# A change to a kernel

A Trainium2 kernel in raw Bass for eight cores. Each change is traced through the code before it is run; then its result is given, and at the end why.

## The inputs

From the reference program:

~~~python
D_MODEL = 1024
BATCH = 8
SEQ = 2048
DEPTH = 2
DEC_BATCH = 128
DEC_SEQ = 1
PAST_LEN = 16384
PAGE_SIZE = 128
N_MIXERS = 2
N_LAYERS_A = (DEPTH + 1) // 2
N_LAYERS_B = DEPTH // 2
D_FF = 2816
CONV_A_WIDTH = 31
CONV_B_WIDTH = 3
RMS_EPS = 1e-6
LN_EPS = 1e-5
FFN_RES_WEIGHT = 0.5
kernel_name = "hybrid_conformer_shortconv_decoder_step"
def setup_inputs(seed: int = 0) -> dict:
    key = jax.random.key(seed)
    ks = iter(jax.random.split(key, 32))
    f32 = jnp.float32
    D = D_MODEL
    def nrm(shape, scale):
        return jax.random.normal(next(ks), shape, f32) * scale
    def gain(shape):
        return 1.0 + 0.02 * jax.random.normal(next(ks), shape, f32)
    return {
        "x_prompt": nrm((BATCH, SEQ, D), 1.0),
        "x_sample": nrm((DEC_BATCH, DEC_SEQ, D), 1.0),
        "state_conv_a": nrm((N_LAYERS_A, DEC_BATCH, CONV_A_WIDTH - 1, D), 1.0),
        "state_conv_b": nrm((N_LAYERS_B, DEC_BATCH, CONV_B_WIDTH - 1, D), 1.0),
        "ffn1_norm": gain((DEPTH, D)),
        "ffn1_w_gate": nrm((DEPTH, D, D_FF), D ** -0.5),
        "ffn1_w_up": nrm((DEPTH, D, D_FF), D ** -0.5),
        "ffn1_w_down": nrm((DEPTH, D_FF, D), D_FF ** -0.5),
        "mix_norm": gain((DEPTH, D)),
        "ffn2_norm": gain((DEPTH, D)),
        "ffn2_w_gate": nrm((DEPTH, D, D_FF), D ** -0.5),
        "ffn2_w_up": nrm((DEPTH, D, D_FF), D ** -0.5),
        "ffn2_w_down": nrm((DEPTH, D_FF, D), D_FF ** -0.5),
        "final_norm": gain((D,)),
        "a_w_pw1": nrm((N_LAYERS_A, D, 2 * D), D ** -0.5),
        "a_b_pw1": nrm((N_LAYERS_A, 2 * D), 0.02),
        "a_w_dw": nrm((N_LAYERS_A, CONV_A_WIDTH, D), CONV_A_WIDTH ** -0.5),
        "a_b_dw": nrm((N_LAYERS_A, D), 0.02),
        "a_ln_g": gain((N_LAYERS_A, D)),
        "a_ln_b": nrm((N_LAYERS_A, D), 0.02),
        "a_w_pw2": nrm((N_LAYERS_A, D, D), D ** -0.5),
        "a_b_pw2": nrm((N_LAYERS_A, D), 0.02),
        "b_w_in": nrm((N_LAYERS_B, D, 3 * D), D ** -0.5),
        "b_w_conv": nrm((N_LAYERS_B, CONV_B_WIDTH, D), CONV_B_WIDTH ** -0.5),
        "b_w_out": nrm((N_LAYERS_B, D, D), D ** -0.5),
    }
~~~

## The kernel

This version passes the check below. Parts that the changes do not touch are left out, as marked.

~~~python
import collections
import contextlib
import numpy as np
import concourse.bass as bass
import concourse.mybir as mybir
from concourse.bass_utils import run_bass_kernel_spmd
F32 = mybir.dt.float32
BF16 = mybir.dt.bfloat16
U8 = mybir.dt.uint8
I16 = mybir.dt.int16
U32 = mybir.dt.uint32
AF = mybir.ActivationFunctionType
# ... lines 13 to 15 left out
D = 1024
DFF = 2816
SEQ = 2048
NSAMP = 16
TT = SEQ + NSAMP
KC = 8
CA_W = 31
CB_W = 3
TILES = [(0, 412), (412, 412), (824, 412), (1236, 412), (1648, 416)]
NT = len(TILES)
# ... lines 26 to 28 left out
FFN_GROUPS = [(0, 6), (6, 8), (14, 8)]
# ... lines 30 to 45 left out
NCONST = 416
PH = 4
# ... lines 48 to 55 left out
NSLOT = 6
SLOT_ELEMS = 2048
HB_W = 2080
O_X = 0
O_XN = O_X + KC * TT * 4
O_HB = O_XN + KC * TT * 2
O_WR = O_HB + KC * HB_W * 2
O_CONST = O_WR + NSLOT * SLOT_ELEMS * 2
O_WQP = O_CONST + NCONST * 4
O_MASK = O_WQP + NG * NTAP * 4
O_ONES = O_MASK + 64
O_ST = O_ONES + 256
O_RS = O_ST + 4096
# ... lines 69 to 78 left out
O_CSB = O_TS + 128
O_QS = O_CSB + 512
O_U = O_S
O_T = O_U + 16384
O_SB = O_T + 8192
# ... lines 84 to 91 stand in the diff
NORMAL_ORDER = [(jj, ti) for jj in range(2) for ti in range(NT)]
FIRST_ORDER = [(0, 0), (0, 1), (1, 0), (1, 1), (0, 2), (1, 2), (0, 3), (1, 3), (0, 4), (1, 4)]
FFN_NORM = [0, 2, 3, 5]
FFN_FIRST_UPDATE = [0, 4, 7, 11]
# ... lines 96 to 98 left out
NORM_GAIN = [C_FFN1N[0], C_MIXN[0], C_FFN2N[0], C_FFN1N[1], C_MIXN[1], C_FFN2N[1], C_FINN]
# ... lines 100 to 103 left out
    def __init__(self, by, name, step=1):
        self.by = by
        self.name = name
        self.step = step
        self.value = {}
        self.place = {}
# ... lines 110 to 113 left out
    def up(self, *key):
        self.total += self.step
        self.clock[self.by] = self.clock.get(self.by, 0) + self.step
        assert self.value.setdefault(key, self.total) == self.total, (self.name, key)
        self.place[key] = self.clock[self.by]
        return self.handle, self.step
    def at(self, *key):
        return self, self.value.get(key, self.step), self.place.get(key, self.step)
# ... lines 122 to 124 left out
    def new(self, *marks):
        out = []
        for mark in marks:
            if mark is None:
                continue
            sig, value, place = mark
            if self.covered.get(sig.by, 0) < place:
                self.covered[sig.by] = place
                out.append((sig.handle, value))
        return out
    def must(self, mark):
        sig, value, place = mark
        self.covered[sig.by] = max(self.covered.get(sig.by, 0), place)
        return sig.handle, value
def weight_units():
    def ffn(f):
        for j0, n in FFN_GROUPS:
# ... lines 142 to 150 left out
    for mp in range(4):
# ... lines 152 to 155 left out
        for kind in "chb":
            yield "bin", kind, cp
    for mp in range(4):
        yield "bout", mp
    yield from ffn(3)
UNITS = list(weight_units())
class Order:
# ... lines 163 to 170 stand in the diff
    def use_banks(self, n):
        self.banks = collections.deque(range(n))
    def bank(self):
        b = self.banks.popleft()
        self.banks.append(b)
        return b
# ... lines 177 to 184 left out
    def queue_norm(self, n, ti, rest=0):
        self.later.append((n, ti, -1))
        for _ in range(rest):
# ... lines 188 to 221 left out
        bank = self.stat()
# ... lines 223 to 239 left out
    def pair_done(self, f, j, last):
        yield "refill", (f, "gate", j - j % 2), last
        yield "refill", (f, "up", j - j % 2), last
    def first_group(self):
# ... lines 244 to 257 left out
        for i, (j, ti) in enumerate(order):
# ... lines 259 to 264 left out
            if i in squares:
                tt, c0 = squares[i]
                for c in range(c0, c0 + 4):
                    yield "square", 0, tt, c
            yield from self.pump(8 if i == 15 else 4)
            if i in sums:
# ... lines 271 to 276 stand in the diff
            for m in range(KC):
                yield (kind,) + key + (m, ti, self.bank())
# ... lines 279 to 283 left out
                elif 0 < ti < NT - 1 and m == 2:
                    self.queue_norm(nxt, ti - 1, 2)
# ... lines 286 to 376 stand in the diff
                yield from self.tiled_final_stage("down", FFN_FIRST_UPDATE[f] + gi, (f, gi))
                for mp in range(4):
                    yield "refill", (f, "down", j0, mp), ("down", f, gi, KC - 1, NT - 1)
# ... lines 380 to 388 left out
        elif c in (5, 7):
            yield "z_mean", i0 + (4 if c == 5 else 6)
        elif c in (6, 8):
# ... lines 392 to 395 left out
        elif c in (3, 4, 6, 8):
# ... lines 397 to 472 left out
        for ti in range(1, NT):
# ... lines 474 to 491 left out
        for mp in range(4):
# ... lines 493 to 499 left out
        for ti in range(NT):
# ... lines 501 to 528 left out
        for mp in range(4):
# ... lines 530 to 534 left out
    for step in Order().whole():
# ... lines 536 to 540 left out
SLOT, FOLLOWS = ring_slots()
# ... lines 542 to 547 left out
def emit(nc, signals):
    def din(name, shape):
        return nc.dram_tensor(name, list(shape), F32, kind="ExternalInput").ap()
    def dout(name, shape):
        return nc.dram_tensor(name, list(shape), F32, kind="ExternalOutput").ap()
# ... lines 553 to 568 left out
    nap = dout("nap", [D, 30])
    nas = dout("nas", [D, NSAMP * 30])
    nbp = dout("nbp", [D, 2])
    nbs = dout("nbs", [D, NSAMP * 2])
# ... lines 573 to 580 left out
    psum = es.enter_context(nc.psum_tensor("ps", [128, 8, 512], F32))
    def view(off, shape, dt):
        isz = 4 if dt in (F32, U32) else 2
        n = int(np.prod(shape))
        v = arena[:, off:off + n * isz].bitcast(dt)
        if len(shape) == 2:
            return v.rearrange("p (a b) -> p a b", a=shape[0])
        if len(shape) == 3:
            return v.rearrange("p (a b c) -> p a b c", a=shape[0], b=shape[1])
        return v
    X = view(O_X, [KC, TT], F32)
    XN = view(O_XN, [KC, TT], BF16)
    HB = view(O_HB, [KC, HB_W], BF16)
# ... lines 594 to 596 left out
    ST = view(O_ST, [2, 512], F32)
# ... lines 598 to 604 stand in the diff
    ACCB3 = view(O_RS + 3072, [512], BF16)
    ACCB = view(O_ACCB, [512], BF16)
# ... lines 607 to 637 left out
    CBB = XN[:, 0:4, 1536:2048]
    CQ = XN[:, 4:8, 1536:2048]
    MV = view(O_SQ + 4096, [2, 512], F32)
# ... lines 641 to 655 stand in the diff
    def signal(by, name, step=1):
        sig = signals.setdefault(name, Signal(by, name, step))
        sig.bind(es.enter_context(nc.semaphore(name)), clock)
        return sig
# ... lines 660 to 665 left out
    unit_in = [landing("unit_in%d" % s) for s in range(NSLOT)]
# ... lines 667 to 670 left out
    nas_out = landing("nas_out")
    states_out = landing("states_out")
# ... lines 673 to 675 left out
    produced = signal("pe", "produced")
    sevened = signal("pe", "sevened")
    downed = signal("pe", "downed")
    norm_summed = signal("pe", "norm_summed")
# ... lines 680 to 689 left out
    logged = signal("act", "logged")
# ... lines 691 to 696 stand in the diff
    mean_squared = signal("act", "mean_squared")
# ... lines 698 to 700 left out
    tap2_done = signal("act", "tap2_done")
# ... lines 702 to 709 stand in the diff
    taps_cast = signal("dve", "taps_cast")
# ... lines 711 to 724 left out
    weight_summed = signal("pool", "weight_summed")
# ... lines 726 to 728 left out
    def slot_view(u):
        rows = dict(FFN_GROUPS)[u[2]] if len(u) == 4 else KC
        return WR[:, SLOT[u], 0:rows * 256].rearrange("p (a b) -> p a b", a=rows)
# ... lines 732 to 746 left out
        r0, rows = u[2], dict(FFN_GROUPS)[u[2]]
# ... lines 748 to 750 left out
    def x_before(upd, m, ti):
        return updated.at(upd - 1, m, ti) if upd > 0 else x_piece(ti, m)
    def x_of_norm(n, ti, c):
        for upd, after in NORM_AFTER_UPDATE.items():
# ... lines 755 to 758 left out
        t0, w = TILES[ti]
# ... lines 760 to 797 left out
    def tensor(e):
        waits = Waits()
        new, must = waits.new, waits.must
        freed = {}
        def group(b, w, terms, done, onto=False):
            for k, (lhs, rhs, marks) in enumerate(terms):
                early = new(*marks)
                for x in early[:-1]:
                    e.wait_ge(*x)
                mm = e.matmul(psum[:, b, 0:w], lhs, rhs, start=(k == 0 and not onto), stop=(k == len(terms) - 1),
                              skip_group_check=onto)
                for x in early[-1:]:
                    mm._wait_ge(*x)
            if done is not None:
                mm.then_inc(*done)
# ... lines 813 to 817 left out
        def unit_mark(unit, half=1):
            if unit in UNITS[0:2] and half == 0:
                return half_in[UNITS.index(unit)].at(0)
            return unit_in[SLOT[unit]].at(unit)
        for x in new(ones_set.at(0)):
            e.wait_ge(*x)
        for what, *a in Order().whole():
# ... lines 825 to 849 left out
            elif what == "products":
                f, j, ti, bg, bu = a
                w = TILES[ti][1]
                ug, uu = (f, "gate", j - j % 2), (f, "up", j - j % 2)
                group(bg, w, xn_terms(ug, j % 2, FFN_NORM[f], ti, [unit_mark(ug, j % 2), freed.get(bg)]), None)
                group(bu, w, xn_terms(uu, j % 2, FFN_NORM[f], ti, [unit_mark(uu, j % 2), freed.get(bu)]), produced.up(f, j, ti))
# ... lines 856 to 897 stand in the diff
                j0, n = FFN_GROUPS[gi]
                ud = (f, "down", j0, m // 2)
                wv = slot_view(ud)
                first = [freed.get(b), gated.at(f, j0 + n - 2, ti), gated.at(f, j0 + n - 1, ti), unit_mark(ud)]
# ... lines 902 to 999 left out
    def scalar(e):
        waits = Waits()
        new, must = waits.new, waits.must
# ... lines 1003 to 1011 left out
        for what, *a in Order().whole():
# ... lines 1013 to 1077 left out
            elif what == "norm_apply":
# ... lines 1079 to 1084 left out
                if split_norm(n, ti) and c == KC - 1:
# ... lines 1086 to 1088 left out
                    e.dma_start(out=ydst[:, c - 1:c + 1, t0:t0 + w], in_=X[:, c - 1:c + 1, t0:t0 + w]).then_inc(*stored.up("y", ti, c))
            elif what == "gate":
                f, j, ti, bg, bu, s = a
                w = TILES[ti][1]
                for x in new(st_freed[s]):
                    e.wait_ge(*x)
                e.activation(out=ST[:, s, 0:w], in_=psum[:, bg, 0:w], func=AF.Silu)._wait_ge(
# ... lines 1096 to 1116 stand in the diff
            elif what == "pw1":
                c, ti, ba, bg, s = a
# ... lines 1119 to 1121 left out
                e.activation(out=ST[:, s, 0:w], in_=psum[:, bg, 0:w], func=AF.Sigmoid, bias=ccol(C_BPW1 + 8 + c), scale=1.0)._wait_ge(
# ... lines 1123 to 1200 left out
    def vector(e):
        waits = Waits()
        new, must = waits.new, waits.must
# ... lines 1204 to 1206 left out
        for what, *a in Order().whole():
            if what == "in_squares":
                squares_read = in_summed.at(a[0])
            elif what == "norm_apply":
# ... lines 1211 to 1217 left out
                if split_norm(n, ti):
                    both = psum[:, bank[0]:bank[1] + 1:bank[1] - bank[0], 0:w // 2]
                    of_x = X[:, c, t0:t0 + w].rearrange("p (h t) -> p h t", h=2)
                    for h0, h1 in ((0, 1), (1, 2)) if c == 2 else ((0, 2),):
                        done = e.scalar_tensor_tensor(out=of_x[:, h0:h1, :], in0=of_x[:, h0:h1, :], scalar=ccol(NORM_GAIN[n] + c),
                                                      in1=both[:, h0:h1, :], op0=ALU.mult, op1=ALU.mult)._wait_ge(
                            *must(rooted.at("rms", n, ti, h1 - 1)))
                    done.then_inc(*applied.up(n, ti, c))
                    continue
                e.scalar_tensor_tensor(out=dst[:, c, t0:t0 + w], in0=X[:, c, t0:t0 + w], scalar=ccol(NORM_GAIN[n] + c),
                                       in1=root_of(n, ti, bank), op0=ALU.mult, op1=ALU.mult)._wait_ge(
                    *must(rooted.at("rms", n, ti))).then_inc(*applied.up(n, ti, c))
            elif what == "gate":
                f, j, ti, bg, bu, s = a
                t0, w = TILES[ti]
# ... lines 1233 to 1283 stand in the diff
                    *must(silued.at(f, j + m, ti))).then_inc(*gated.up(f, j + m, ti))
            elif what == "down":
                f, gi, m, ti, b = a
                t0, w = TILES[ti]
                upd = FFN_FIRST_UPDATE[f] + gi
                for x in new(x_before(upd, m, ti)):
                    e.wait_ge(*x)
                if split_norm(NORM_AFTER_UPDATE.get(upd), ti) and m == KC - 1:
                    for h, cols in enumerate(halves(ti)):
                        xh = X[:, m, t0 + cols.start:t0 + cols.stop]
                        e.scalar_tensor_tensor(out=xh, in0=psum[:, b, cols], scalar=0.5, in1=xh, op0=ALU.mult, op1=ALU.add)._wait_ge(
# ... lines 1295 to 1430 left out
            elif what == "bout":
# ... lines 1432 to 1435 left out
                e.tensor_tensor(out=X[:, m, t0:t0 + w], in0=psum[:, b, 0:w], in1=X[:, m, t0:t0 + w], op=ALU.add)._wait_ge(
                    *must(bouted.at(m, ti))).then_inc(*updated.up(BOUT_UPDATE, m, ti))
    def gpsimd(e):
        waits = Waits()
        new, must = waits.new, waits.must
        tile_added = None
# ... lines 1442 to 1448 stand in the diff
            e.wait_ge(*x)
        for half in range(2):
            if half:
                load_x(e, 1)
            for v in range(2):
                c0 = half * 128
                e.dma_start(out=slot_view(UNITS[v])[:, :, c0:c0 + 128], in_=unit_source(UNITS[v])[:, :, c0:c0 + 128]).then_inc(
                    *(unit_in[v].up(UNITS[v]) if half else half_in[v].up(0)))
        for ti in range(2, NT):
# ... lines 1458 to 1460 left out
        for what, *a in Order().whole():
# ... lines 1462 to 1484 left out
            elif what == "norm_apply":
                n, ti, c, bank = a
                if on_pool(n, ti, c):
# ... lines 1488 to 1490 left out
                    e.tensor_tensor(out=X[:, c, t0:t0 + w], in0=X[:, c, t0:t0 + w], in1=pool_root(ti),
                                    op=ALU.mult).then_inc(*pool_applied.up(n, ti, c))
# ... lines 1493 to 1495 left out
            elif what == "refill":
                unit, last = a
                if unit in FOLLOWS:
                    for x in new(behind[last[0]].at(*last[1:])):
# ... lines 1500 to 1531 stand in the diff
                for x in new(evicted.at(i), ln_read[r]):
# ... lines 1533 to 1535 left out
                e.tensor_tensor(out=CQ[:, r, :], in0=cslot(i), in1=cslot(i), op=ALU.mult).then_inc(*ln_squared.up(i))
# ... lines 1537 to 1544 left out
        new = waits.new
# ... lines 1546 to 1707 left out
~~~

## The check

Each version is built for the chip and then run in the instruction-level simulator with its race detector on. The run must end, and the outputs must be finite and agree with the reference within bounds. A version can fail by a data race, a semaphore race, a deadlock, NaN or inf, wrong values, a read of memory that it has not written, or a refusal by the build. The simulator fills memory that was never written with NaN and refuses most reads of bytes that still belong to an earlier tile.

## Change 1, to the kernel above

~~~diff
--- before.py
+++ after.py
@@ -84,8 +84,8 @@
 NPAIR = 2
 TW = TILES[0][1]
 O_TSUM = O_S
-O_WSUM = O_TSUM + NPAIR * 3 * 4 * TW * 2
-O_ACCB = max(O_SB + 4096, O_QS + 512, O_WSUM + 12 * 1024)
+O_WSUM = O_TSUM + NPAIR * 4 * 4 * TW * 2
+O_ACCB = max(O_SB + 4096, O_QS + 512, O_WSUM + 4 * 1024)
 ARENA = O_ACCB + 1024
 X_PIECES = [4, 2, 2, 1, 1]
 SUM_AT = 3
@@ -163,8 +163,10 @@
     def __init__(self):
         self.use_banks(6)
         self.next_stat = 0
-        self.next_set = 0
-        self.sum_set = {}
+        self.sums_ahead = collections.deque()
+        self.sum_place = {}
+        self.made = set()
+        self.aside = collections.deque()
         self.next_st = 0
         self.later = collections.deque()
         self.sum_bank = {}
@@ -271,6 +273,9 @@
                 self.queue_norm(0, sums[i])
             if (j, ti) in ((1, 4), (3, 4), (5, 4)):
                 yield from self.pair_done(0, j, ("products", 0, j, ti))
+                yield from self.next_sums()
+        self.h_sums(0, 0, 0)
+        self.h_sums(0, 0, 1)
     def tiled_final_stage(self, kind, upd, key):
         nxt = NORM_AFTER_UPDATE[upd]
         for ti in range(NT):
@@ -286,91 +291,158 @@
                 elif ti == NT - 1 and m == 1:
                     self.queue_norm(nxt, ti - 1, 1)
         self.queue_norm(nxt, NT - 1)
-    def weight_sums(self, f, j):
-        self.sum_set[f, j] = self.next_set
-        self.next_set ^= 1
-        yield "weight_sums", f, j, self.sum_set[f, j]
-    def seven_products(self, f, j, p):
+    def plain_pair(self, f, j):
+        return j < (6 if f == 0 else 2)
+    def start_sums(self, f):
+        assert not self.sums_ahead
+        self.nsum = 0
+        for gi, (j0, n) in enumerate(FFN_GROUPS):
+            for j in range(j0, j0 + n, 2):
+                if not self.plain_pair(f, j):
+                    self.sums_ahead.extend([(f, "gate", j), (f, "up", j)])
+            if gi < len(FFN_GROUPS) - 1:
+                self.sums_ahead.extend((f, "down", j0, mp) for mp in range(4))
+    def next_sums(self):
+        if self.sums_ahead:
+            unit = self.sums_ahead.popleft()
+            self.sum_place[unit] = self.nsum % 3
+            self.nsum += 1
+            yield "weight_sums", unit, self.sum_place[unit], self.nsum == 3
+    def x_sums(self, f, gi, p, which):
+        for i in which:
+            self.aside.append(("x_sum", f, gi, p, i))
+    def h_sums(self, f, gi, p):
+        for i in (3, 1, 2, 4):
+            self.aside.append(("h_sum", f, gi, p, i))
+    def spare(self, n):
+        for _ in range(n):
+            if self.aside:
+                self.made.add(self.aside[0])
+                yield self.aside.popleft()
+    def seven(self, i, unit, banks, gi, p):
+        f = unit[0]
+        if i in (1, 5, 6, 7, 4):
+            kind = "h_sum" if unit[1] == "down" else "x_sum"
+            for need in {5: [1], 6: [2], 7: [3], 4: [4]}.get(i, []):
+                assert (kind, f, 0 if kind == "x_sum" and need in (1, 3) else gi, p, need) in self.made
+        yield "seven", i, unit, banks, gi, p, self.sum_place[unit]
+    def seven_products(self, f, j, p, release=False):
+        gi = sum(j >= j0 for j0, _ in FFN_GROUPS) - 1
         ga, gb, ua, ub, gc, uc = [self.banks.popleft() for _ in range(6)]
         self.banks.extend((gb, ub, ga, gc, ua, uc))
-        g = "gate", (ga, gb, gc)
-        u = "up", (ua, ub, uc)
-        key = f, j, p, self.sum_set[f, j]
-        yield ("seven", 1) + g + key
-        yield ("first_copy",) + g + key
-        yield ("seven", 2) + g + key
-        yield ("sum11",) + g + key
-        yield ("seven", 1) + u + key
-        yield ("first_copy",) + u + key
-        yield ("seven", 2) + u + key
-        yield ("sum11",) + u + key
+        g = "gate", (ga, gb, gc), f, j, p
+        u = "up", (ua, ub, uc), f, j, p
+        ug = (f, "gate", j), (ga, gb, gc), gi, p
+        uu = (f, "up", j), (ua, ub, uc), gi, p
+        key = f, j, p
+        yield from self.seven(1, *ug)
+        yield ("first_copy",) + g
+        yield from self.seven(2, *ug)
+        yield ("sum11",) + g
+        yield from self.seven(1, *uu)
+        yield ("first_copy",) + u
+        yield from self.seven(2, *uu)
+        yield ("sum11",) + u
         yield ("quarter", 0, 0, gb, ub, 0) + key
-        yield ("seven", 6) + g + key
-        yield ("second_copy",) + g + key
-        yield ("seven", 5) + g + key
-        yield ("seven", 6) + u + key
-        yield ("second_copy",) + u + key
-        yield ("seven", 7) + g + key
-        yield ("third_copy",) + g + key
-        yield ("sum22",) + g + key
-        yield ("seven", 5) + u + key
-        yield ("seven", 7) + u + key
-        yield ("third_copy",) + u + key
-        yield ("sum22",) + u + key
+        yield from self.spare(1)
+        yield from self.seven(6, *ug)
+        yield ("second_copy",) + g
+        yield from self.seven(5, *ug)
+        yield from self.seven(6, *uu)
+        yield ("second_copy",) + u
+        yield from self.seven(7, *ug)
+        yield ("third_copy",) + g
+        yield ("sum22",) + g
+        yield from self.seven(5, *uu)
+        yield from self.seven(7, *uu)
+        yield ("third_copy",) + u
+        yield ("sum22",) + u
         yield ("quarter", 1, 1, gb, ub, 1) + key
-        yield ("seven", 4) + g + key
+        yield from self.spare(1)
+        yield from self.seven(4, *ug)
         yield ("quarter_silu", 1, 0, ga, ua, 0) + key
-        yield ("seven", 3) + g + key
-        yield ("sum12",) + g + key
+        yield from self.seven(3, *ug)
+        yield ("sum12",) + g
         yield ("quarter_silu", 0, 1, gc, uc, 1) + key
-        yield ("seven", 4) + u + key
+        if release:
+            yield from self.next_sums()
+        yield from self.seven(4, *uu)
         yield ("quarter_gate", 1, 0, ga, ua, 0) + key
-        yield ("seven", 3) + u + key
-        yield ("sum12",) + u + key
+        yield from self.seven(3, *uu)
+        yield ("sum12",) + u
         yield ("quarter_gate", 0, 1, gc, uc, 1) + key
+        yield from self.spare(1)
+        if release:
+            yield from self.next_sums()
+    def seven_downs(self, f, gi, mp):
+        a0, b0, a1, b1, c0, c1 = [self.banks.popleft() for _ in range(6)]
+        self.banks.extend((b0, b1, c0, a0, c1, a1))
+        banks = (a0, b0, c0), (a1, b1, c1)
+        unit = f, "down", FFN_GROUPS[gi][0], mp
+        last = gi, mp, banks
+        for i, p, after in ((1, 0, "clone"), (1, 1, "clone"), (5, 0, "22c"), (2, 0, "11"), (6, 0, "12a"), (5, 1, "22c"), (2, 1, "11"),
+                            (6, 1, "12a"), (7, 0, "22a"), (3, 0, "12c"), (7, 1, "22a"), (4, 0, "21"), (3, 1, "12c"), (4, 1, "21")):
+            yield from self.seven(i, unit, banks[p], gi, p)
+            yield "down_clone" if after == "clone" else "down_add", unit, gi, mp, p, banks[p], after
+            if mp == 3:
+                if i == 6:
+                    self.x_sums(f, gi + 1, p, (2,))
+                if i == 4:
+                    self.x_sums(f, gi + 1, p, (4,))
+            if (i, p) in ((6, 1), (3, 0), (4, 0), (4, 1)):
+                yield from self.spare(1)
     def ffn(self, f, hold=3):
         rate = 4 if f == 1 else 2
+        self.start_sums(f)
         for gi, (j0, n) in enumerate(FFN_GROUPS):
+            last = gi == len(FFN_GROUPS) - 1
             if f == 0 and gi == 0:
                 yield from self.first_group()
             for j in range(j0, j0 + n, 2):
                 if f == 0 and gi == 0:
                     continue
-                if j + 2 < j0 + n:
-                    yield from self.weight_sums(f, j + 2)
                 if j == 0:
+                    yield from self.next_sums()
+                    yield from self.next_sums()
                     for it, (jj, ti) in enumerate(FIRST_ORDER):
                         item = yield from self.products(f, jj, ti)
                         yield from self.gate(item)
                         yield from self.pump(rate if it < hold else max(rate, 3), hold=it < hold)
-                        if 4 <= it < 8:
-                            yield "column_sum", f, 0, it - 4
+                        if it == 3:
+                            self.x_sums(f, 0, 0, (3, 1, 2, 4))
+                        yield from self.spare(1)
                     yield from self.pair_done(f, j + 1, ("products", f, j + 1, NT - 1))
+                    yield from self.next_sums()
+                    self.x_sums(f, 0, 1, (3, 1, 2, 4))
                     continue
                 yield from self.seven_products(f, j, 0)
                 if j > 2:
-                    yield from self.seven_products(f, j, 1)
+                    if not last and j + 2 == j0 + n:
+                        self.h_sums(f, gi, 0)
+                    yield from self.seven_products(f, j, 1, release=True)
+                    if not last and j + 2 == j0 + n:
+                        self.h_sums(f, gi, 1)
                 for jj in range(2):
                     item = yield from self.products(f, j + jj, NT - 1)
                     yield from self.gate(item)
-                    if j == 2:
-                        yield "column_sum", f, 1, 2 * jj
-                        yield "column_sum", f, 1, 2 * jj + 1
+                    yield from self.spare(3)
                 if j == 2:
-                    yield from self.seven_products(f, j, 1)
-                    yield from self.pair_done(f, j, ("seven", f, j, 1, "up", 3))
+                    yield from self.seven_products(f, j, 1, release=True)
+                    yield from self.pair_done(f, j, ("seven", (f, "up", j), 1, 3))
                 else:
                     yield from self.pair_done(f, j, ("products", f, j + 1, NT - 1))
-            if gi < len(FFN_GROUPS) - 1:
-                for m in range(KC):
-                    if m == 4:
-                        yield from self.weight_sums(f, j0 + n)
-                    for ti in range(NT):
-                        yield "down", f, gi, m, ti, self.bank()
-                    if f == 0 and gi == 0:
-                        yield "column_sum", 0, m // 4, m % 4
-                    if m % 2 == 1:
-                        yield "refill", (f, "down", j0, m // 2), ("down", f, gi, m, NT - 1)
+            if not last:
+                yield from self.spare(8)
+                for mp in range(4):
+                    yield from self.seven_downs(f, gi, mp)
+                    for m in (2 * mp, 2 * mp + 1):
+                        yield "down", f, gi, m, NT - 1, self.bank()
+                        yield from self.spare(1)
+                        if f == 0 and gi == 0 and m < 4:
+                            self.x_sums(0, 0, m // 2, ((3, 1)[m % 2],))
+                    yield from self.next_sums()
+                    yield "refill", (f, "down", j0, mp), ("down", f, gi, 2 * mp + 1, NT - 1)
+                yield from self.spare(8)
             else:
                 if f == 0:
                     yield ("taps_load",)
@@ -598,7 +670,7 @@
     RS = view(O_RS, [2, 512], F32)
     SQ = view(O_SQ, [KC, 512], BF16)
     SQF = view(O_SQ, [4, 512], F32)
-    TSUM = view(O_TSUM, [NPAIR * 3 * 4, TW], BF16)
+    TSUM = view(O_TSUM, [NPAIR * 4 * 4, TW], BF16)
     SQA = view(O_HB + 4 * HB_W * 2, [7, 512], F32)
     SQ0 = view(O_CB, [8, 512], F32)
     ACCB0 = view(O_HB + 4 * HB_W * 2 + 14336, [512], BF16)
@@ -641,15 +713,21 @@
     ID32 = CONST[:, C_ID32:C_ID32 + 32]
     WDW = CONST[:, C_WDW:C_WDW + KC * CA_W].rearrange("p (c k) -> p c k", c=KC)
     WCB = CONST[:, C_WCB:C_WCB + KC * CB_W].rearrange("p (c k) -> p c k", c=KC)
-    def weight_sum(s, kind, i):
-        n = s * 8 + (0 if kind == "gate" else 4) + i
-        return view(O_WQP + n * 1024 if n < 4 else O_WSUM + (n - 4) * 1024, [4, 128], BF16)
-    def column_sum(p, i):
+    def weight_sum(place, i, rows=4):
+        off = (O_WQP, O_WSUM, O_RS)[place] + i * 1024
+        return view(off, [rows, 128], BF16)
+    def pair_of_tiles(p):
+        return [slice(TILES[ti][0], TILES[ti][0] + TW) for ti in (2 * p, 2 * p + 1)]
+    def x_sum(p, i):
         if i == 1:
-            t0, w = TILES[2 * p + 1]
-            return XN[:, 0:4, t0:t0 + w]
-        n = (p * 3 + {2: 0, 3: 1, 4: 2}[i]) * 4
+            return XN[:, 0:4, pair_of_tiles(p)[1]]
+        n = (p * 4 + {3: 0, 2: 1, 4: 2}[i]) * 4
         return TSUM[:, n:n + 4, :]
+    def h_sum(p, i, rows):
+        if i == 1:
+            return HB[:, 0:rows, pair_of_tiles(p)[1]]
+        n = (p * 4 + {2: 1, 4: 2, 3: 3}[i]) * 4
+        return TSUM[:, n:n + rows, :]
     def ccol(c0, n=1):
         return CONST[:, c0:c0 + n]
     clock = {}
@@ -691,6 +769,7 @@
     rooted = signal("act", "rooted")
     silued = signal("act", "silued")
     copied = signal("act", "copied")
+    cloned = signal("act", "cloned")
     sigmoided = signal("act", "sigmoided")
     state_shifted = signal("act", "state_shifted")
     evicted = signal("act", "evicted")
@@ -702,8 +781,10 @@
     ones_set = signal("dve", "ones_set")
     applied = signal("dve", "applied")
     gated = signal("dve", "gated")
-    column_summed = signal("dve", "column_summed")
+    x_summed = signal("dve", "x_summed")
+    h_summed = signal("dve", "h_summed")
     quarter_summed = signal("dve", "quarter_summed")
+    part_added = signal("dve", "part_added")
     last_updated = signal("dve", "last_updated")
     updated = signal("dve", "updated")
     v_zeroed = signal("dve", "v_zeroed")
@@ -856,42 +937,61 @@
                 freed[bg] = silued.at(f, j, ti)
                 freed[bu] = gated.at(f, j, ti)
             elif what == "seven":
-                i, kind, (ba, bb, bc), f, j, p, s = a
-                n0, n1 = (slice(TILES[ti][0], TILES[ti][0] + TW) for ti in (2 * p, 2 * p + 1))
-                wv = slot_view((f, kind, j))
-                q = f, j, p, kind
+                i, unit, (ba, bb, bc), gi, p, place = a
+                f, kind, j = unit[:3]
+                n0, n1 = pair_of_tiles(p)
+                wv = slot_view(unit)
+                if kind == "down":
+                    r = dict(FFN_GROUPS)[j] // 2
+                    of = HB
+                    summed_at = [None] + [h_summed.at(f, gi, p, t) for t in range(1, 5)]
+                    columns = [None] + [h_sum(p, t, r) for t in range(1, 5)]
+                    ready = {2: [cloned.at(unit, p)], 6: [cloned.at(unit, p)], 7: [part_added.at(unit, p, "12a")],
+                             4: [part_added.at(unit, p, "22a")], 3: [part_added.at(unit, p, "22c")]}.get(i, [])
+                else:
+                    r = 4
+                    of = XN
+                    summed_at = [None] + [x_summed.at(f, 0 if t in (1, 3) else gi, p, t) for t in range(1, 5)]
+                    columns = [None] + [x_sum(p, t) for t in range(1, 5)]
+                    q = f, j, p, kind
+                    ready = {6: [copied.at(*q, 1)], 7: [copied.at(*q, 2)], 4: [copied.at(*q, 3)], 3: [quarter_summed.at(*q, 22)]}.get(i, [])
                 if i == 1:
-                    b, left, right = ba, wv[:, 0:4, 0:128], XN[:, 0:4, n0]
-                    marks = [unit_mark((f, kind, j)), freed.get(ba)]
+                    b, left, right = ba, wv[:, 0:r, 0:128], of[:, 0:r, n0]
+                    marks = [unit_mark(unit), freed.get(ba)]
+                    if kind == "down":
+                        n = dict(FFN_GROUPS)[j]
+                        marks += [freed.get(bb), gated.at(f, j + n - 2, 2 * p), gated.at(f, j + n - 1, 2 * p)]
                 elif i == 2:
-                    b, left, right = bb, wv[:, 4:8, 0:128], XN[:, 4:8, n0]
-                    marks = [freed.get(bb)]
+                    b, left, right = bb, wv[:, r:2 * r, 0:128], of[:, r:2 * r, n0]
+                    marks = [] if kind == "down" else [freed.get(bb)]
                 elif i == 3:
-                    b, left, right = bc, weight_sum(s, kind, 3), XN[:, 4:8, n1]
-                    marks = [weight_summed.at(f, j, kind, 3), quarter_summed.at(*q, 22)]
+                    b, left, right = bc, weight_sum(place, 3, r), of[:, r:2 * r, n1]
+                    marks = [weight_summed.at(unit, 3)]
                 elif i == 4:
-                    b, left, right = ba, wv[:, 4:8, 128:256], column_sum(p, 4)
-                    marks = [column_summed.at(f, p, 4), copied.at(*q, 3)]
+                    b, left, right = ba, wv[:, r:2 * r, 128:256], columns[4]
+                    marks = [summed_at[4]]
                 elif i == 5:
-                    b, left, right = bc, weight_sum(s, kind, 0), column_sum(p, 1)
-                    marks = [weight_summed.at(f, j, kind, 0), column_summed.at(f, p, 1), freed.get(bc)]
+                    b, left, right = bc, weight_sum(place, 0, r), columns[1]
+                    marks = [weight_summed.at(unit, 0), summed_at[1], freed.get(bc)]
                 elif i == 6:
-                    b, left, right = ba, weight_sum(s, kind, 1), column_sum(p, 2)
-                    marks = [weight_summed.at(f, j, kind, 1), column_summed.at(f, p, 2), copied.at(*q, 1)]
+                    b, left, right = ba, weight_sum(place, 1, r), columns[2]
+                    marks = [weight_summed.at(unit, 1), summed_at[2]]
                 else:
-                    b, left, right = ba, weight_sum(s, kind, 2), column_sum(p, 3)
-                    marks = [weight_summed.at(f, j, kind, 2), column_summed.at(f, p, 3), copied.at(*q, 2)]
-                group(b, TW, [(left[:, k, :], right[:, k, :], marks if k == 0 else []) for k in range(4)],
-                      sevened.up(*q, i), onto=i in (3, 4, 6, 7))
-                if i == 3:
-                    if kind == "gate":
-                        freed[ba] = silued.at(f, j + 1, 2 * p)
-                        freed[bb] = silued.at(f, j + 1, 2 * p + 1)
-                        freed[bc] = silued.at(f, j, 2 * p + 1)
-                    else:
-                        freed[ba] = gated.at(f, j + 1, 2 * p)
-                        freed[bb] = gated.at(f, j + 1, 2 * p + 1)
-                        freed[bc] = gated.at(f, j, 2 * p + 1)
+                    b, left, right = ba, weight_sum(place, 2, r), columns[3]
+                    marks = [weight_summed.at(unit, 2), summed_at[3]]
+                group(b, TW, [(left[:, k, :], right[:, k, :], marks + ready if k == 0 else []) for k in range(r)],
+                      sevened.up(unit, p, i), onto=i in (3, 4, 6, 7) or kind == "down" and i == 2)
+                if kind == "down":
+                    upd = FFN_FIRST_UPDATE[f] + gi
+                    m = 2 * unit[3]
+                    freed[ba] = updated.at(upd, m + 1, 2 * p)
+                    freed[bb] = updated.at(upd, m, 2 * p)
+                    freed[bc] = updated.at(upd, m, 2 * p + 1)
+                elif i == 3:
+                    by = silued if kind == "gate" else gated
+                    freed[ba] = by.at(f, j + 1, 2 * p)
+                    freed[bb] = by.at(f, j + 1, 2 * p + 1)
+                    freed[bc] = by.at(f, j, 2 * p + 1)
             elif what == "down":
                 f, gi, m, ti, b = a
                 t0, w = TILES[ti]
@@ -1096,21 +1196,25 @@
                     *must(produced.at(f, j, ti))).then_inc(*silued.up(f, j, ti))
                 st_freed[s] = gated.at(f, j, ti)
             elif what in ("first_copy", "second_copy", "third_copy"):
-                kind, (ba, bb, bc), f, j, p, s = a
+                kind, (ba, bb, bc), f, j, p = a
                 q = f, j, p, kind
                 row = (0 if kind == "gate" else 1) + (2 if what == "second_copy" else 0)
                 i, n = {"first_copy": (1, 1), "second_copy": (6, 2), "third_copy": (7, 3)}[what]
                 for x in new(tile_added, copy_read[row]):
                     e.wait_ge(*x)
                 e.activation(out=SQF[:, row, 0:TW], in_=psum[:, ba, 0:TW], func=AF.Copy)._wait_ge(
-                    *must(sevened.at(*q, i))).then_inc(*copied.up(*q, n))
+                    *must(sevened.at((f, kind, j), p, i))).then_inc(*copied.up(*q, n))
                 copy_read[row] = quarter_summed.at(*q, {1: 11, 2: 12, 3: 22}[n])
+            elif what == "down_clone":
+                unit, gi, mp, p, (ba, bb, bc), after = a
+                e.activation(out=psum[:, bb, 0:TW], in_=psum[:, ba, 0:TW], func=AF.Copy)._wait_ge(
+                    *must(sevened.at(unit, p, 1))).then_inc(*cloned.up(unit, p))
             elif what in ("quarter", "quarter_silu"):
-                m, n, bg, bu, s, f, j, p, _ = a
+                m, n, bg, bu, s, f, j, p = a
                 ti = 2 * p + n
                 for x in new(st_freed[s]):
                     e.wait_ge(*x)
-                ready = sevened.at(f, j, p, "gate", 4) if (m, n) == (1, 0) else quarter_summed.at(f, j, p, "gate", 10 * m + n + 11)
+                ready = sevened.at((f, "gate", j), p, 4) if (m, n) == (1, 0) else quarter_summed.at(f, j, p, "gate", 10 * m + n + 11)
                 e.activation(out=ST[:, s, 0:TW], in_=psum[:, bg, 0:TW], func=AF.Silu)._wait_ge(
                     *must(ready)).then_inc(*silued.up(f, j + m, ti))
                 st_freed[s] = gated.at(f, j + m, ti)
@@ -1233,51 +1337,85 @@
                 jj = j - max(j0 for j0, _ in FFN_GROUPS if j0 <= j)
                 e.tensor_tensor(out=HB[:, jj, t0:t0 + w], in0=ST[:, s, 0:w], in1=psum[:, bu, 0:w], op=ALU.mult)._wait_ge(
                     *must(silued.at(f, j, ti))).then_inc(*gated.up(f, j, ti))
-            elif what == "column_sum":
-                f, p, step = a
-                n0, n1 = (slice(TILES[ti][0], TILES[ti][0] + TW) for ti in (2 * p, 2 * p + 1))
-                last = 5 if f == 0 else 1
-                if step == 0:
-                    if f == 1:
-                        for x in new(nas_out.at(KC - 1), states_out.at("nap")):
-                            e.wait_ge(*x)
-                    if f == 3:
-                        for x in new(states_out.at("nbs")):
-                            e.wait_ge(*x)
-                    e.tensor_tensor(out=column_sum(p, 3), in0=XN[:, 4:8, n1], in1=XN[:, 0:4, n1],
-                                    op=ALU.subtract).then_inc(*column_summed.up(f, p, 3))
-                elif step == 1:
-                    for x in new(produced.at(f, last, 2 * p + 1)):
-                        e.wait_ge(*x)
-                    e.tensor_tensor(out=column_sum(p, 1), in0=XN[:, 0:4, n1], in1=XN[:, 0:4, n0],
-                                    op=ALU.subtract)._wait_ge(*must(column_summed.at(f, p, 3))).then_inc(*column_summed.up(f, p, 1))
-                elif step == 2:
-                    e.tensor_tensor(out=column_sum(p, 2), in0=XN[:, 4:8, n1], in1=column_sum(p, 1),
-                                    op=ALU.subtract)._wait_ge(*must(column_summed.at(f, p, 1))).then_inc(*column_summed.up(f, p, 2))
-                else:
-                    e.tensor_tensor(out=column_sum(p, 4), in0=XN[:, 4:8, n0], in1=column_sum(p, 2),
-                                    op=ALU.subtract)._wait_ge(*must(column_summed.at(f, p, 2))).then_inc(*column_summed.up(f, p, 4))
+            elif what == "x_sum":
+                f, gi, p, i = a
+                n0, n1 = pair_of_tiles(p)
+                if i == 3 and f == 1:
+                    for x in new(nas_out.at(KC - 1), states_out.at("nap")):
+                        e.wait_ge(*x)
+                if i == 3 and f == 3:
+                    for x in new(states_out.at("nbs")):
+                        e.wait_ge(*x)
+                if i == 1:
+                    for x in new(produced.at(f, 5 if f == 0 else 1, 2 * p + 1), x_summed.at(f, 0, p, 3)):
+                        e.wait_ge(*x)
+                if gi > 0:
+                    for x in new(sevened.at((f, "down", FFN_GROUPS[gi - 1][0], 3), p, 6 if i == 2 else 4)):
+                        e.wait_ge(*x)
+                if i in (2, 4):
+                    for x in new(x_summed.at(f, 0, p, 1) if i == 2 else x_summed.at(f, gi, p, 2)):
+                        e.wait_ge(*x)
+                one, two = {1: (XN[:, 0:4, n1], XN[:, 0:4, n0]), 2: (XN[:, 4:8, n1], x_sum(p, 1)),
+                            3: (XN[:, 4:8, n1], XN[:, 0:4, n1]), 4: (XN[:, 4:8, n0], x_sum(p, 2))}[i]
+                e.tensor_tensor(out=x_sum(p, i), in0=one, in1=two, op=ALU.subtract).then_inc(*x_summed.up(f, gi, p, i))
+            elif what == "h_sum":
+                f, gi, p, i = a
+                j0, n = FFN_GROUPS[gi]
+                r = n // 2
+                n0, n1 = pair_of_tiles(p)
+                if i == 3:
+                    for x in new(gated.at(f, j0 + n - 2, 2 * p + 1), gated.at(f, j0 + n - 1, 2 * p + 1),
+                                 sevened.at((f, "down", FFN_GROUPS[gi - 1][0], 3), p, 7) if gi else None):
+                        e.wait_ge(*x)
+                elif i == 1:
+                    for x in new(gated.at(f, j0 + n - 1, 2 * p), h_summed.at(f, gi, p, 3)):
+                        e.wait_ge(*x)
+                elif (f, gi) != (0, 0):
+                    for x in new(sevened.at((f, "up", j0 + n - 2), p, 6 if i == 2 else 4)):
+                        e.wait_ge(*x)
+                if i in (2, 4):
+                    for x in new(h_summed.at(f, gi, p, 1 if i == 2 else 2)):
+                        e.wait_ge(*x)
+                one, two = {1: (HB[:, 0:r, n1], HB[:, 0:r, n0]), 2: (HB[:, r:n, n1], h_sum(p, 1, r)),
+                            3: (HB[:, r:n, n1], HB[:, 0:r, n1]), 4: (HB[:, r:n, n0], h_sum(p, 2, r))}[i]
+                e.tensor_tensor(out=h_sum(p, i, r), in0=one, in1=two, op=ALU.subtract).then_inc(*h_summed.up(f, gi, p, i))
+            elif what == "down_add":
+                unit, gi, mp, p, (ba, bb, bc), part = a
+                f = unit[0]
+                upd = FFN_FIRST_UPDATE[f] + gi
+                m = 2 * mp + (1 if part in ("21", "22a", "22c") else 0)
+                ti = 2 * p + (0 if part in ("11", "21") else 1)
+                b = {"11": bb, "22c": bc, "12c": bc}.get(part, ba)
+                ready = sevened.at(unit, p, {"11": 2, "22c": 5, "12c": 3, "12a": 6, "22a": 7, "21": 4}[part])
+                before = {"12c": part_added.at(unit, p, "12a"), "22a": part_added.at(unit, p, "22c")}.get(part, x_before(upd, m, ti))
+                done = [part_added.up(unit, p, part)] if part in ("12a", "22c") else [updated.up(upd, m, ti)]
+                t0 = TILES[ti][0]
+                for x in new(before):
+                    e.wait_ge(*x)
+                e.scalar_tensor_tensor(out=X[:, m, t0:t0 + TW], in0=psum[:, b, 0:TW], scalar=0.5, in1=X[:, m, t0:t0 + TW],
+                                       op0=ALU.mult, op1=ALU.add)._wait_ge(*must(ready)).then_inc(*done[0])
             elif what in ("sum11", "sum22", "sum12"):
-                kind, (ba, bb, bc), f, j, p, s = a
+                kind, (ba, bb, bc), f, j, p = a
                 q = f, j, p, kind
+                unit = f, kind, j
                 row = (0 if kind == "gate" else 1) + (2 if what == "sum12" else 0)
                 if what == "sum11":
-                    out, other, ready, mark, n = bb, bb, sevened.at(*q, 2), copied.at(*q, 1), 11
+                    out, other, ready, mark, n = bb, bb, sevened.at(unit, p, 2), copied.at(*q, 1), 11
                 elif what == "sum22":
                     out, other, ready, n = bb, bc, copied.at(*q, 3), 22
                     mark = (silued if kind == "gate" else gated).at(f, j, 2 * p)
                 else:
-                    out, other, ready, mark, n = bc, bc, sevened.at(*q, 3), copied.at(*q, 2), 12
+                    out, other, ready, mark, n = bc, bc, sevened.at(unit, p, 3), copied.at(*q, 2), 12
                 for x in new(mark):
                     e.wait_ge(*x)
                 e.tensor_tensor(out=psum[:, out, 0:TW], in0=SQF[:, row, 0:TW], in1=psum[:, other, 0:TW],
                                 op=ALU.add)._wait_ge(*must(ready)).then_inc(*quarter_summed.up(*q, n))
             elif what in ("quarter", "quarter_gate"):
-                m, n, bg, bu, s, f, j, p, _ = a
+                m, n, bg, bu, s, f, j, p = a
                 ti = 2 * p + n
                 t0 = TILES[ti][0]
                 jj = j + m - max(j0 for j0, _ in FFN_GROUPS if j0 <= j)
-                up = sevened.at(f, j, p, "up", 4) if (m, n) == (1, 0) else quarter_summed.at(f, j, p, "up", 10 * m + n + 11)
+                up = sevened.at((f, "up", j), p, 4) if (m, n) == (1, 0) else quarter_summed.at(f, j, p, "up", 10 * m + n + 11)
                 for x in new(up):
                     e.wait_ge(*x)
                 e.tensor_tensor(out=HB[:, jj, t0:t0 + TW], in0=ST[:, s, 0:TW], in1=psum[:, bu, 0:TW], op=ALU.mult)._wait_ge(
@@ -1442,7 +1580,7 @@
         acc_read = {}
         count = collections.Counter()
         ln_read = [None] * 4
-        set_read = [None] * 2
+        place_read = [None] * 3
         def load_unit(u):
             e.dma_start(out=slot_view(u), in_=unit_source(u)).then_inc(*unit_in[SLOT[u]].up(u))
         for x in new(x_in[0, 0].at(0)):
@@ -1500,32 +1638,31 @@
                         e.wait_ge(*x)
                     load_unit(FOLLOWS[unit])
             elif what == "weight_sums":
-                f, j, s = a
-                if f == 1 and j == 2:
+                unit, place, first_there = a
+                f, kind, j = unit[:3]
+                if unit == (1, "gate", 2):
                     for x in new(nas_out.at(KC - 1), states_out.at("nap")):
                         e.wait_ge(*x)
-                if f == 3 and j == 2:
+                if unit == (3, "gate", 2):
                     for x in new(states_out.at("nbs")):
                         e.wait_ge(*x)
-                for x in new(set_read[s]):
-                    e.wait_ge(*x)
-                for first in range(2):
-                    for kind in ("gate", "up"):
-                        wv = slot_view((f, kind, j))
-                        for x in new(unit_in[SLOT[f, kind, j]].at((f, kind, j))):
-                            e.wait_ge(*x)
-                        s0, s1, s2, s3 = (weight_sum(s, kind, i) for i in range(4))
-                        a11, a21 = wv[:, 0:4, 0:128], wv[:, 0:4, 128:256]
-                        a12, a22 = wv[:, 4:8, 0:128], wv[:, 4:8, 128:256]
-                        if first == 0:
-                            e.tensor_tensor(out=s0, in0=a21, in1=a22, op=ALU.add).then_inc(*weight_summed.up(f, j, kind, 0))
-                            e.tensor_tensor(out=s2, in0=a11, in1=a21, op=ALU.subtract).then_inc(*weight_summed.up(f, j, kind, 2))
-                        else:
-                            e.tensor_tensor(out=s1, in0=s0, in1=a11, op=ALU.subtract)._wait_ge(
-                                *must(weight_summed.at(f, j, kind, 0))).then_inc(*weight_summed.up(f, j, kind, 1))
-                            e.tensor_tensor(out=s3, in0=a12, in1=s1, op=ALU.subtract)._wait_ge(
-                                *must(weight_summed.at(f, j, kind, 1))).then_inc(*weight_summed.up(f, j, kind, 3))
-                set_read[s] = sevened.at(f, j, 1, "up", 3)
+                if first_there:
+                    for x in new(rooted.at("rms", FFN_NORM[f], NT - 1), norm_summed.at(0, 3)):
+                        e.wait_ge(*x)
+                for x in new(place_read[place], unit_in[SLOT[unit]].at(unit)):
+                    e.wait_ge(*x)
+                r = dict(FFN_GROUPS)[j] // 2 if kind == "down" else 4
+                wv = slot_view(unit)
+                s0, s1, s2, s3 = (weight_sum(place, i, r) for i in range(4))
+                a11, a21 = wv[:, 0:r, 0:128], wv[:, 0:r, 128:256]
+                a12, a22 = wv[:, r:2 * r, 0:128], wv[:, r:2 * r, 128:256]
+                e.tensor_tensor(out=s0, in0=a21, in1=a22, op=ALU.add).then_inc(*weight_summed.up(unit, 0))
+                e.tensor_tensor(out=s2, in0=a11, in1=a21, op=ALU.subtract).then_inc(*weight_summed.up(unit, 2))
+                e.tensor_tensor(out=s1, in0=s0, in1=a11, op=ALU.subtract)._wait_ge(
+                    *must(weight_summed.at(unit, 0))).then_inc(*weight_summed.up(unit, 1))
+                e.tensor_tensor(out=s3, in0=a12, in1=s1, op=ALU.subtract)._wait_ge(
+                    *must(weight_summed.at(unit, 1))).then_inc(*weight_summed.up(unit, 3))
+                place_read[place] = sevened.at(unit, 1, 3)
             elif what == "ln_square":
                 (i,) = a
                 r = i % 4
~~~

### Trace

1. Hunks in order.
- Layout: `O_TSUM` now holds 4 sums per pair, `O_WSUM` shrinks to 4 KiB, `ARENA` follows.
- `Order.__init__`: queues `sums_ahead`, `aside`; set `made`; dict `sum_place`.
- `first_group`: calls `next_sums` and queues eight `h_sum` steps.
- Order of the FFN: weight sums per unit in three places, `seven_downs` with banks (a0,b0,c0),(a1,b1,c1), and plain `down` only for the last tile.
- Views: `TSUM`, `weight_sum(place, i, rows)`, `x_sum`, `h_sum`.
- Signals: `cloned` (act); `x_summed`, `h_summed`, `part_added` (dve).
- PE: `seven` serves gate, up and down, and rewrites `freed`.
- ACT: `down_clone`, PSUM bank to PSUM bank; signal keys change.
- DVE: `x_sum`, `h_sum`, `down_add`.
- Pool: `weight_sums` for one unit, with `place_read`.

2. Space. `TSUM` takes 2·4·4·412·2 = 26368 bytes and the weight sums 4096, so the end is O_S + 30464. Before it was 19776 + 12288 = 32064. The region shrinks, and `h_sum(p, 3, 4)` ends at row 32 of 32. Closed.

3. Are weight sums made before they are used? `SLOT` units in f=0 enter `sums_ahead` as down(0) ×4, then eight gate/up units, then down(6) ×4, then eight more: 24. The first group pops three, at its three `pair_done` calls. `seven_downs` for mp=0..2 uses those three, and mp=3 uses the one popped after mp=0. After four downs seven are popped, so gate and up of j=6 (units 4 and 5) exist. For f=1 the calls are 2+1 before j=2, and units 0 and 1 are gate and up of j=2. `sum_place[unit]` raises no KeyError in these trips, and with 27 calls for 24 units in f=0 `assert not self.sums_ahead` holds at the next `start_sums`.

4. Do the `made` assertions hold at the first `seven_downs`? `first_group` queues `h_sums(0,0,0)` and `h_sums(0,0,1)`, eight entries. `yield from self.spare(8)` drains all of them before mp=0. The check for i=5 needs `("h_sum", 0, 0, p, 1)`, which is present. The build gets past this.

5. Accumulating onto a cloned bank. `down_clone` copies `psum[:, ba, 0:TW]` into `psum[:, bb, 0:TW]`, and product 2 follows with `onto` true, so without a start flag. The Trainium skill's PSUM page states that ScalarE writes do not change the written-bits, and that a matmul without `first_mm` adds where the bit is set. Are the bits of bb set over columns 0:412? The six banks rotate through products of width 412 or 416 in the first group, each writing all 128 partitions of its columns. The bits are set, so the product adds. The copy is legal: ScalarE reads and writes PSUM, with a 4-byte dtype.

6. Ordering of the clone. Product 1 carries `marks += [freed.get(bb), ...]`, so bb is drained before product 1 is issued, and ACT waits `sevened.at(unit, p, 1)`. Product 2 and product 6 wait `cloned.at(unit, p)`, so bb is complete and ba has been read before either is altered. Closed.

7. Bank release for the down products. The end of the PE branch reads:
`if kind == "down":` ... `freed[ba] = updated.at(upd, m + 1, 2 * p)`, `freed[bb] = updated.at(upd, m, 2 * p)`, `freed[bc] = updated.at(upd, m, 2 * p + 1)`, then `elif i == 3:`.
The `i == 3` condition guards only gate and up. For down the three assignments run after every product, product 1 included. Does any later product of the same unit and p look `freed` up? Product 5 does: `marks = [weight_summed.at(unit, 0), summed_at[1], freed.get(bc)]`.

8. First trip: f=0, gi=0, mp=0, upd = 0. The list starts (1,0), (1,1), (5,0). At (1,0), after the matmuls, `freed[c0] = updated.at(0, 0, 1)`. At (1,1), `freed[c1] = updated.at(0, 0, 3)`. At (5,0) `freed.get(c0)` is therefore `updated.at(0, 0, 1)`, the update that this same unit will make, rather than the release by the bank's previous user.

9. Who increments `updated` for (0, 0, 1)? In `down_add`, m = 2·mp + 0 and ti = 2p + 1 with a part outside `("12a", "22c")` leaves only `"12c"`. Its `ready` is `sevened.at(unit, p, 3)`. Product (3,0) stands tenth in the `seven_downs` list, after (5,0). PE issues its stream in order, and the wait sits on the first matmul of product 5, so product 3 cannot start until that wait passes. The cycle is: product 5 waits for update 12c, 12c waits for product 3, product 3 is behind product 5.

10. Can `Waits.new` drop that wait? It drops a mark only if `covered[sig.by]` has reached its place. `updated` belongs to "dve", and its place is that of the 12c add. PE has so far waited on DVE marks such as `gated` and old releases, all placed earlier in the DVE order. The other marks of product 5 are `weight_summed` (pool) and `h_summed` 1, also earlier. The wait is emitted.

11. Could `at` return the weak default instead? `at` falls back to `self.step` for keys not yet counted. The PE code already needs forward marks from engines emitted later, such as `gated.at(f, j, ti)` in `freed`, and `signals.setdefault` keeps signals across calls of `emit`. The lines calling `emit` are left out, but a passing kernel with such forward marks needs the real values. The wait then carries the true count.

12. Is there an escape through DVE? DVE executes `down_add` in order: "22c" for p=0 waits `sevened` 5, which never comes, so 12c is not reached either. ACT and Pool cannot raise `updated` of tile 1 for that piece; the key is counted once by DVE.

13. Remaining places, briefly. Place 2 overlays `RS`; its first use waits `rooted.at("rms", FFN_NORM[f], NT - 1)`. Place 0 overlays the tap region, whose wait is left out. `h_sum` 3 waits both last `gated` marks of tile 2p+1. In `x_sum`, i=2 for gi>0 waits the last `sevened` 6 of the down products that read the same `TSUM` rows. Nothing found here comes before step 9.

14. Weighing. The self-wait of product 5 holds on every schedule and is met at the first down unit of the first FFN, before any output is written. Steps 3 and 4 show that the order generation reaches it without an assertion. The forecast is a deadlock: PE stands at product 5 on c0, DVE at the add 22c, and the other engines follow.

Verdict before the run: it deadlocks (chance of passing: 4 in 100).

### Result

The version deadlocked.

~~~text
DeadlockException: Deadlock detected!
simulate(): machine quiescent with 47 timeline(s) still parked — deadlock:
  core 0 I-13881: parked on SemWait { wait: SyncWait { sync_type: semaphore, id: 145, ant_name: Some("sevened"), wait_mode: sem_ge_imm, wait_value: Some(15), wait_reg: None }, receive_overhead_ns: 8 }
  core 0 I-16058: parked on SemWait { wait: SyncWait { sync_type: semaphore, id: 145, ant_name: Some("sevened"), wait_mode: sem_ge_imm, wait_value: Some(3), wait_reg: None }, receive_overhead_ns: 7 }
  core 0 I-19211: parked on SemWait { wait: SyncWait { sync_type: semaphore, id: 145, ant_name: Some("sevened"), wait_mode: sem_ge_imm, wait_value: Some(13), wait_reg: None }, receive_overhead_ns: 8 }
  core 0 I-20872: parked on SemWait { wait: SyncWait { sync_type: semaphore, id: 144, ant_name: Some("produced"), wait_mode: sem_ge_imm, wait_value: Some(46), wait_reg: None }, receive_overhead_ns: 0 }
[cut]
~~~

## Trying a fix

Steps 7 to 9 found it: `sevened` 3 is product (5, 0), awaited by add 22c; 13 is (3, 1), 15 the next unit's first. Release belongs after product 4. Product 4 also waits on `part_added` "22a", never raised; that add raises `updated` of m + 1, tile 2p + 1.

~~~diff
--- before.py
+++ after.py
@@ -948,5 +948,6 @@
                     columns = [None] + [h_sum(p, t, r) for t in range(1, 5)]
                     ready = {2: [cloned.at(unit, p)], 6: [cloned.at(unit, p)], 7: [part_added.at(unit, p, "12a")],
-                             4: [part_added.at(unit, p, "22a")], 3: [part_added.at(unit, p, "22c")]}.get(i, [])
+                             4: [updated.at(FFN_FIRST_UPDATE[f] + gi, 2 * unit[3] + 1, 2 * p + 1)],
+                             3: [part_added.at(unit, p, "22c")]}.get(i, [])
                 else:
                     r = 4
@@ -982,5 +983,5 @@
                 group(b, TW, [(left[:, k, :], right[:, k, :], marks + ready if k == 0 else []) for k in range(r)],
                       sevened.up(unit, p, i), onto=i in (3, 4, 6, 7) or kind == "down" and i == 2)
-                if kind == "down":
+                if kind == "down" and i == 4:
                     upd = FFN_FIRST_UPDATE[f] + gi
                     m = 2 * unit[3]
@@ -988,5 +989,5 @@
                     freed[bb] = updated.at(upd, m, 2 * p)
                     freed[bc] = updated.at(upd, m, 2 * p + 1)
-                elif i == 3:
+                elif kind != "down" and i == 3:
                     by = silued if kind == "gate" else gated
                     freed[ba] = by.at(f, j + 1, 2 * p)
~~~

Product 5 now looks up the previous user's release, and the new releases exist before the next unit takes the banks. Product 4 now waits for add 22a, which needs only product 7 and add 22c, both earlier, so no cycle arises. Space is unchanged. The risk is a further fault hidden behind the first down unit, in an overlay or in the sums of a later FFN, where left-out lines decide. Chance of passing: 77 in 100.

The patched version passed the check.

The patched version ends its run with right values, which confirms that the self-wait is gone; it was not run on a chip. It cures the fault and adds no order beyond what the in-place add into ba needs. No run tested the product 4 hunk alone, so the race it closes is argued from the code. Nothing of the change is given up, and no further key without an `up` was found in the printed down branch.

## Why change 1 failed

The rule is the code's: a bank's release mark must name its previous reader until the unit's last lookup of that bank. The earlier kernel kept it by setting `freed` only under `if i == 3:`, after its last product. A chip would hang too: the Trainium skill's tensor engine page says matmuls start in program order, and its page on hangs lists unsatisfiable waits as a cause.

The second fault's rule is that a wait protects only if its key has an `up`. Without one, `at` returns the default first count, already reached by earlier adds. Product 4 could then write ba while DVE's add "22a" still reads it.

The trace in hindsight. The forecast of a deadlock was right. Steps 7 to 10 decided it and hold. The recount gives 27 calls, 24 units, 30464 bytes. Step 1 is too wide where it says that plain `down` serves only the last tile: that holds for the first two groups of an FFN, while `tiled_final_stage` still yields it for every tile of the last group. The forecast does not rest on this.

Step 11 argues about `at` partly from left-out lines that call `emit`; the result agrees that a real count was waited for.

The trace missed a fault that its run did not reach: `part_added.at(unit, p, "22a")` has no matching `up`, since "22a" raises `updated`. Step 6 follows ba only as far as the clone and product 6, not to product 4.

To carry over. When one handler serves several products of a unit and a release table is rewritten inside it, check that the rewrite comes after the unit's last lookup of each bank; also check that each key waited for has an `up` under that very key.
